# A change to a kernel

A Trainium2 kernel in raw Bass. Each change is traced through the code before it is run; then its result is given, and at the end why.

## The inputs

From the reference program:

~~~python
D_MODEL = 2048
BATCH = 1
SEQ = 256
DEPTH = 2
CHUNK = 64
N_MIXERS = 2
N_A = (DEPTH + N_MIXERS - 1) // N_MIXERS
N_B = DEPTH // N_MIXERS
NORM_EPS = 1e-6
SGU_BLOCK = 128
SGU_WIDTH = 2 * D_MODEL
SGU_GROUPS = 16
SGU_GROUP_DIM = SGU_WIDTH // SGU_GROUPS
MLA_HEADS = 16
Q_LORA_RANK = 448
KV_LORA_RANK = 512
QK_NOPE_DIM = 128
QK_ROPE_DIM = 64
V_HEAD_DIM = 128
MLA_WIDTH = MLA_HEADS * V_HEAD_DIM
ROPE_THETA = 10000.0
Q_BLOCK = 128
N_MIXERS_2 = 3
HEAD_DIM = 64
ROPE_DIM = HEAD_DIM // 4
ROPE_THETA_2 = 500000.0
NORM_EPS_2 = 1e-5
A_HEADS = D_MODEL // HEAD_DIM
A_KV_HEADS = A_HEADS // 8
A_GROUP = A_HEADS // A_KV_HEADS
A_WIDTH = A_HEADS * HEAD_DIM
A_KV_WIDTH = A_KV_HEADS * HEAD_DIM
A_IN = 2 * A_WIDTH + 2 * A_KV_WIDTH
A_WINDOW = 128
A_QBLOCK = 128
B_HEADS = D_MODEL // HEAD_DIM
B_KV_GROUPS = 4
B_GROUP = B_HEADS // B_KV_GROUPS
B_WIDTH = B_HEADS * HEAD_DIM
B_KV_WIDTH = B_KV_GROUPS * HEAD_DIM
B_N_BRANCH = 3
CMP_BLOCK = 32
CMP_STRIDE = 16
SLC_BLOCK = 64
def setup_inputs(seed=0):
    out = dict(first_inputs(seed))
    for name, value in second_inputs(seed + 1).items():
        if name != "x":
            out[name + "_2"] = value
    return out
def setup_inputs(seed=0):
    import zlib
    import numpy as np
    out = dict(_drawn_inputs(seed))
    spreads = {}
    factors = {'ada_b': 2.928,
     'sgu_norm_g': 5.804,
     'sgu_b_s': 4.799,
     'mla_q_norm_g': 8.0,
     'mla_kv_norm_g': 3.65,
     'norm_w_2': 8.0,
     'final_norm_w_2': 7.806,
     'a_sinks_2': 4.903,
     'b_cmp_k_pos_2': 8.0,
     'b_cmp_v_pos_2': 16.032}
    for name, (base, spread) in spreads.items():
        noise = np.random.default_rng([zlib.crc32(name.encode()), seed]).standard_normal(out[name].shape)
        drawn = base * np.exp(spread * noise) if base else spread * noise
        out[name] = __import__('jax').numpy.asarray(drawn.astype(out[name].dtype))
    for name, factor in factors.items():
        out[name] = (out[name] * factor).astype(out[name].dtype)
    return out
~~~

## The kernel

This version passes the check below. Parts that the changes do not touch are left out, as marked.

~~~python
from contextlib import ExitStack
import numpy as np
import concourse.bass as bass
from concourse import mybir
from concourse.alu_op_type import AluOpType as ALU
F32 = mybir.dt.float32
F32R = mybir.dt.float32r
I32 = mybir.dt.int32
ACT = mybir.ActivationFunctionType
AX = mybir.AxisListType.X
ds = bass.ds
P = 128
S = 256
TB = S // P
D = 2048
KT = D // P
NB = 512
CHUNK_KT = 4
SPLIT_KT = 2
RING = 4
SCPB = KT // SPLIT_KT
LEAD = RING - 1
# ... lines 23 to 41 left out
ADA_C = 512
ADA_N = D // ADA_C
# ... lines 44 to 84 left out
def build(nc, T, stages=STAGES):
    es = ExitStack()
    with es:
# ... lines 88 to 169 left out
        rope_t = [take(TB * HPP * 32) for _ in range(4)]
        krT = take(S)
        q_sb = [take(TB * HPP * QKD).rearrange("p (t n) -> p t n", t=TB) for _ in range(2)]
# ... lines 173 to 177 left out
        prob = [take(SCW) for _ in range(HPP)]
        probT = [take(SCW) for _ in range(HPP)]
# ... lines 180 to 226 left out
        sums2 = [sm(TB * HG) for _ in range(3)]
# ... lines 228 to 242 left out
        proj_free = sem("proj_free")
        ada_full = [sem(f"ada_full{j}") for j in range(4)]
        ada_used = sem("ada_used")
        acc_zero = sem("acc_zero")
        acc_init = sem("acc_init")
        cols_done = sem("cols_done")
        aff_ready = sem("aff_ready")
        gate_rows = sem("gate_rows")
        gate_read = sem("gate_read")
# ... lines 252 to 263 left out
        v_norm = sem("v_norm")
# ... lines 265 to 272 left out
        yT_done = sem("yT_done")
# ... lines 274 to 348 left out
        chunk_base, block_base, chunks_per, split_base, whole_base = {}, {}, {}, {}, {}
        c_at = b_at = s_at = 0
        for name, blocks, chunks, split in (
                ("sgu_v", 8, SCPB, 1), ("sgu_uz", 16, SCPB, 1), ("sgu_out", 4, 2 * SCPB, 1),
# ... lines 353 to 356 left out
            chunk_base[name], block_base[name], chunks_per[name], split_base[name] = c_at, b_at, chunks, s_at
# ... lines 358 to 363 left out
        def x_final(idx, b):
            if idx <= 2:
                return x_blk, 4 * (idx - 1) + b + 1
            return proj_free, block_base[("a_out", "b_out")[idx - 3]] + b + 1
        more_after = {"sgu_out": stages >= 2, "mla_out": stages >= 3, "a_out": stages >= 4}
# ... lines 369 to 376 left out
        CREDIT = {"ptc_act": 1, "ptc_dve": 1, "ogc_done": 1, "og_done": 1, "ada_used": ADA_N, "pt_done": 2, "pv_done": 1,
# ... lines 378 to 382 left out
        def group_splits(places, m, g, split_chunk, last, tail_too):
            def split_at(where):
                if last or (where == "tail" and not tail_too):
                    return
                for i in places[m.branches].get(where, ()):
                    split_chunk(f"{m.name}_q", SCPB * (g + 1), 2 + LEAD + i)
# ... lines 389 to 391 left out
        def _(sp):
# ... lines 393 to 401 left out
            def raw_chunk(name, c, src, slot, first=False):
                if not first:
# ... lines 404 to 406 left out
            def stream(name, n0, n1, w, col0, cpb=SCPB, width=NB):
# ... lines 408 to 412 left out
                else:
                    with sp.Fori(n0, n1) as i:
                        body(i)
            w_in = T["sgu_w_in"][0]
            for j in range(RING):
                raw_chunk("sgu_v", j, w_in[j * 256:(j + 1) * 256, SGU_W:SGU_W + NB], j, first=True)
            def ada0_tile(t, us, first=False):
                for u in us:
                    for m in range(2):
                        q = 2 * u + m
                        if not first:
# ... lines 424 to 426 left out
            ada0_tile(0, range(2), first=True)
            with sp.Fori(1, KT // 2) as t:
# ... lines 429 to 434 left out
            def uz_block(n):
# ... lines 436 to 439 left out
                for part in range(2):
# ... lines 441 to 445 left out
                    for j in range(SCPB):
                        raw_chunk("sgu_uz", 2 * SCPB * n + part * SCPB + j,
                                  w_in[j * 256:(j + 1) * 256, ds(part * 2 * SGU_W + n * NB, NB)], j % RING)
            uz_block(0)
            with sp.Fori(1, 8) as n:
                uz_block(n)
            stream("sgu_out", 0, 4, T["sgu_w_out"][0], 0, cpb=2 * SCPB)
            if stages >= 2:
                stream("mla_in", 0, 6, T["mla_w_in"][0], 0)
                with sp.Fori(0, 4) as i:
# ... lines 456 to 479 left out
                sp.dma_start(w2v, T["b_cmp_v_w2_2"][0].rearrange("(k p) n -> p k n", p=P)).then_inc(w2_in, 16)
                stream("b_q", 0, 4, w, 0)
                stream("b_out", 0, 4, T["b_w_out_2"][0], 0)
            if stages < 5:
                sp.wait_ge(*x_final(stages, 3))
            for tb in range(TB):
                if stages == 5:
                    sp.wait_ge(out_ready, tb + 1)
                sp.dma_start(T["out"][0][tb * P:(tb + 1) * P, :], (x_sb if stages < 5 else y_sb)[:, tb, :]
                             ).then_inc(out_in, 16)
            sp.wait_ge(out_in, 16 * TB)
        ADA_STAGES = ((0, 2 * D, 1), (1, 0, 0), (1, D, 1), (1, 2 * D, 0))
        @block.gpsimd
        def _(pool):
            pool.memset(ones[:, :], 1.0).then_inc(ones_set, 1)
            def ada_chunks(stage, t):
                layer, col, _ = ADA_STAGES[stage]
                T_ = t + KT * stage
                for j in range(ADA_N):
                    if not (isinstance(T_, int) and T_ == 0):
                        pool.wait_ge(ada_used, ADA_N * T_ + (j + 1))
                    pool.dma_start(ada_buf[:, j, :],
                                   T["ada_w"][layer][ds(t * P, P), col + j * ADA_C:col + (j + 1) * ADA_C]
                                   ).then_inc(ada_full[j], 16)
            zeroed = [0]
            def init_acc(half, layer, col):
                acc = ada_acc[:, half * D:(half + 1) * D]
                pool.memset(acc, 0.0).then_inc(acc_zero, 1)
                zeroed[0] += 1
                pool.wait_ge(acc_zero, zeroed[0])
                pool.dma_start(acc[0:1, :], T["ada_b"][layer:layer + 1, col:col + D]).then_inc(acc_init, 16)
# ... lines 511 to 518 stand in the diff
                    pool.wait_ge(gate_rows, 4)
# ... lines 520 to 526 stand in the diff
            if stages >= 2:
                pool.wait_ge(proj_free, block_base["sgu_out"] + 4)
                pool.dma_start(gate_g[:, :], T["post_g"][1:2, :].to_broadcast([P, D])).then_inc(postg_in, 16)
            if stages >= 4:
                for j in range(RING):
                    pool.wait_ge(w1_used, j + 1)
                    pool.dma_start(w1_ring[:, j], T["b_cmp_v_w1_2"][0][j * 512:(j + 1) * 512, :]
                                   .rearrange("(k p) n -> p k n", p=P)).then_inc(w1_full[1][j], 16)
            if stages >= 5:
                pool.wait_ge(w_used, block_done("b_q", NKV - 1))
                pool.dma_start(last_gain, T["final_norm_w_2"].rearrange("(a n) -> a n", a=1).to_broadcast([P, D])
                               ).then_inc(gain_in, 16)
        N_NORMS = min(stages + 1, 5)
        @block.tensor
        def _(pe):
            pe.wait_ge(consts_in, 32)
            pe.wait_ge(ones_set, 1)
            def gemm_k(k, hi, lo, bank, name, c, n_k=KT, width=NB, norm=None):
                j = k // SPLIT_KT
                if k % SPLIT_KT == 0:
                    pe.wait_ge(lo_done, c + (split_base[name] + j + 1))
                    if norm is not None:
                        pe.wait_ge(xT_free[j % 2], norm * KT // 4 + j // 2 + 1)
                w_hi, w_lo = (split_ring[:, j % RING, e, k % SPLIT_KT, 0:width] for e in range(2))
                for tb in range(TB):
                    out = ps[:, bank + tb, 0:width]
                    pe.matmul(out, hi(k, tb), w_hi, start=(k == 0), stop=False)
                    pe.matmul(out, hi(k, tb), w_lo, start=False, stop=False)
                    mm = pe.matmul(out, lo(k, tb), w_hi, start=False, stop=(k == n_k - 1))
                if k % SPLIT_KT == SPLIT_KT - 1:
                    mm.then_inc(w_used, 1)
                    if norm is not None and j + 2 < KT // 2:
                        norm_transpose(norm, j + 2)
            def gemm_split(hi, lo, bank, name, c, n_k=KT, width=NB, norm=None):
                for k in range(n_k):
                    gemm_k(k, hi, lo, bank, name, c, n_k, width, norm)
# ... lines 563 to 565 left out
            yT_parts = (parts((yT_hi, yT_hi))[0],
# ... lines 567 to 581 left out
            def ada_columns(n_cols, acc_lo, at):
                for f in range(n_cols):
                    mm = pe.matmul(ps[:, 4, at + f:at + f + 1], ada_acc[:, acc_lo + f * P:acc_lo + (f + 1) * P],
                                   ones[:, 0:1], start=True, stop=True)
                return mm
# ... lines 587 to 591 left out
            ada_columns(2 * KT, 0, 0).then_inc(cols_done, 1)
            norm_start(0)
            def v_blocks(i, first=False):
                for u in range(2):
                    if not first:
                        pe.wait_ge(proj_free, 2 * i + u - 1)
                    gemm_split(*hT_parts, 2 * u, "sgu_v", 2 * SCPB * i + SCPB * u, norm=0 if first and not u else None)
            v_blocks(0, first=True)
            with pe.Fori(1, 4) as i:
                v_blocks(i)
            pe.wait_ge(ada_used, CREDIT["ada_used"] + ADA_N * KT)
            for bank in range(2):
                pe.wait_ge(xT_free[bank], KT // 4)
            gate_row_sums(D)
            def mix(n):
                pe.wait_ge(wcur_done, n + 1)
                for tb in range(TB):
                    for g in range(GPB):
                        mm = pe.matmul(ps[:, 4 + tb, g * SGU_GD:(g + 1) * SGU_GD], w_cur[:, g, :],
                                       v_sb[:, tb, ds(n * NB + g * SGU_GD, SGU_GD)], start=True, stop=True)
                mm.then_inc(mix_done, 1)
            def y_transposes(n):
                pe.wait_ge(y_done, n + 1)
                if not (isinstance(n, int) and n == 0):
                    pe.wait_ge(yT_done, n)
                for tb in range(TB):
                    for k in range(NB // P):
                        mm = pe.transpose(ps[:, 6 + tb, k * P:(k + 1) * P], y_t[:, tb, k * P:(k + 1) * P], ident)
                mm.then_inc(yt_done, 1)
            def uz(n, first=False):
                b0 = block_base["sgu_uz"]
                if not first:
                    pe.wait_ge(proj_free, b0 + 2 * n - 1)
# ... lines 625 to 649 stand in the diff
                        if not first:
                            pe.wait_ge(proj_free, block_base[name] + 2 * i + u - 1)
                        gemm_split(*hT_parts, 2 * u, name, 2 * SCPB * i + SCPB * u, norm=1 if first and not u else None)
                norm_start(1)
                pe.wait_ge(proj_free, block_base["mla_in"])
                in_blocks("mla_in", 0, first=True)
                with pe.Fori(1, 3) as i:
                    in_blocks("mla_in", i)
                pe.wait_ge(ada_used, CREDIT["ada_used"] + 4 * KT * ADA_N)
                pe.wait_ge(aff_ready, 2)
                for bank in range(2):
                    pe.wait_ge(xT_free[bank], 2 * KT // 4)
                gate_row_sums(0)
                pe.wait_ge(c_normed, 1)
                pe.wait_ge(proj_free, block_base["mla_heads"])
                pe.wait_ge(gate_read, 8)
                for k in range(4):
                    for tb in range(TB):
                        at = (k % 2) * S + tb * P
                        pe.transpose(ps[0:QL_P, 6 + k // 2, at:at + P], craw[:, tb, k * QL_P:(k + 1) * QL_P], ident)
                        pe.transpose(ps[:, 4 + k // 2, at:at + P],
                                     craw[:, tb, QL + k * P:QL + (k + 1) * P], ident)
                for tb in range(TB):
                    mm = pe.transpose(ps[0:ROPE, 2, tb * P:(tb + 1) * P], craw[:, tb, QL + KVL:QL + KVL + ROPE], ident)
                mm.then_inc(cT_turned, 1)
                pe.wait_ge(cT_act, 1)
                pe.wait_ge(cT_dve, 1)
                c0, b0 = chunk_base["mla_heads"], block_base["mla_heads"]
                def q_gemm(pair, par):
                    for k in range(4):
                        gemm_k4(k, cqT, 0, pair, 2 * par, HPP * QKD, QL_P)
# ... lines 681 to 694 left out
                def heads(i, par, last=False):
# ... lines 696 to 698 left out
                    pe.wait_ge(ptc_act, CREDIT["ptc_act"] + p)
                    pe.wait_ge(ptc_dve, CREDIT["ptc_dve"] + p)
# ... lines 701 to 711 left out
                    pe.wait_ge(ogc_done, CREDIT["ogc_done"] + p)
# ... lines 713 to 720 left out
                    pe.wait_ge(og_done, CREDIT["og_done"] + p)
# ... lines 722 to 733 left out
                        pe.wait_ge(exp_done, 2 * p + h + 1)
                        for b in range(3):
                            mm = pe.transpose(ps[:, 6 + h, b * P:(b + 1) * P], prob[h][:, b * P:(b + 1) * P], ident)
                        mm.then_inc(pt_done, 1)
                    if not last:
                        kv_gemm(nxt, nxt[1], (0, 1))
                    pe.wait_ge(ptc_act, CREDIT["ptc_act"] + p + 1)
                    pe.wait_ge(ptc_dve, CREDIT["ptc_dve"] + p + 1)
                    for h in range(HPP):
                        v = lambda tb: kv_sb[par][:, tb, h * S + NOPE:(h + 1) * S]
                        at = h * S
                        pe.matmul(ps[:, 4, at:at + P], probT[h][:, 0:P], v(0), start=True, stop=True)
                        pe.matmul(ps[:, 4, at + P:at + 2 * P], probT[h][:, P:2 * P], v(0), start=True, stop=False)
                        mm = pe.matmul(ps[:, 4, at + P:at + 2 * P], probT[h][:, 2 * P:3 * P], v(1),
                                       start=False, stop=True)
                    mm.then_inc(pv_done, 1)
                    if not last:
                        kv_gemm(nxt, nxt[1], (2, 3))
                    pe.wait_ge(og_done, CREDIT["og_done"] + p + 1)
                    for h in range(HPP):
                        for tb in range(TB):
                            at = h * S + tb * P
                            mm = pe.transpose(ps[:, 5, at:at + P], og[:, tb, h * VH:(h + 1) * VH], ident)
                    mm.then_inc(ogt_done, 1)
                q_gemm((0, 0), 0)
                kv_gemm((0, 0), 0)
                with pe.Fori(0, 3) as i:
                    for par in range(2):
                        heads(i, par)
                heads(3, 0)
                heads(3, 1, last=True)
# ... lines 765 to 774 stand in the diff
            def kvz(m):
                name = m.name
                if m.branches == 1:
                    gemm_split(*hT_parts, 0, "a_kvz", 0, norm=2)
                    z_name, z_at = "a_kvz", 1
                else:
                    b0 = block_base["b_kv"]
                    for b in range(4):
                        if b >= 2:
                            pe.wait_ge(proj_free, b0 + b - 1)
                        gemm_split(*hT_parts, 2 * (b % 2), "b_kv", SCPB * b, width=NB if b < 3 else 96,
                                   norm=None if b else 3)
                    z_name, z_at = "b_z", 0
                b0 = block_base[z_name] + z_at
                def z_blocks(i, us=range(2)):
                    for u in us:
                        b = 2 * i + u
                        pe.wait_ge(proj_free, b0 + b - 1)
                        gemm_split(*hT_parts, 2 * ((z_at + u) % 2), z_name, SCPB * (b + z_at))
                z_blocks(0)
                for br in range(m.branches):
                    pe.wait_ge(m.kdup, br + 1)
                    if br:
                        pe.wait_ge(m.kT_act, br)
                        pe.wait_ge(m.kT_dve, br)
                    for g in range(NKV):
                        for tb in range(TB):
                            at = (g % 2) * S + tb * P
                            mm = pe.transpose(ps[:, 4 + g // 2, at:at + P], k_dup[br][:, tb, g * P:(g + 1) * P], ident)
                    mm.then_inc(m.k_turned, 1)
                if m.branches == 2:
                    for c in range(2):
# ... lines 807 to 843 left out
            def groups(m):
                name, NU = m.name + "_q", m.units
                b0 = block_base[name]
# ... lines 847 to 882 left out
                def first_queries(g):
                    pe.wait_ge(proj_free, b0 + g)
                    for k in range(tail):
                        gemm_k(k, *hT_parts, 0, name, SCPB * g)
                def group(g, last=False, tail_too=True):
                    k_next = [tail]
                    def next_queries(where):
                        for _ in range(0 if last else fill.get(where, 0)):
                            gemm_k(k_next[0], *hT_parts, 0, name, SCPB * (g + 1))
# ... lines 892 to 951 left out
                for k in range(KT):
                    gemm_k(k, *hT_parts, 0, name, 0)
# ... lines 954 to 960 left out
                with pe.Fori(0, NKV - 2) as g:
# ... lines 962 to 965 left out
            for m, idx in ((ma, 2), (mb, 3)):
                if m is not None:
                    norm_start(idx)
                    pe.wait_ge(proj_free, block_base["a_kvz" if idx == 2 else "b_kv"])
# ... lines 970 to 975 left out
        def _(act):
# ... lines 977 to 997 left out
            def split_chunk(name, c, j):
                g, slot = chunk_base[name], j % RING
                act.wait_ge(raw_full[slot], filled_at(split_base[name], c, j))
                if not (isinstance(c, int) and g + c + j < RING):
                    act.wait_ge(w_used, c + (g + j - RING + 1))
                act.activation(split_ring[:, slot, 0], raw_ring[:, slot], ACT.Copy).then_inc(hi_done, 1)
            def splits(name, c, n=SCPB, more=True, start=LEAD):
                for j in range(start, LEAD + n if more else n):
                    split_chunk(name, c, j)
            def hT_copies(idx, name):
                if idx < 2:
                    act.wait_ge(aff_ready, idx + 1)
                for kp in range(KT // 2):
# ... lines 1011 to 1020 left out
                    if kp >= 2:
                        split_chunk(name, 0, kp + 1)
# ... lines 1023 to 1025 left out
            for j in range(LEAD):
                split_chunk("sgu_v", 0, j)
            hT_copies(0, "sgu_v")
            def v_blocks(i, first=False):
                for u in range(2):
                    splits("sgu_v", 2 * SCPB * i + SCPB * u, start=HT_NEXT if first and not u else LEAD)
# ... lines 1032 to 1034 left out
            v_blocks(0, first=True)
            with act.Fori(1, 4) as i:
# ... lines 1037 to 1044 left out
            def uz(n, first=False):
                b0 = block_base["sgu_uz"]
                splits("sgu_uz", 2 * SCPB * n)
                if not first:
                    act.wait_ge(y_done, n)
                act.wait_ge(w_used, block_done("sgu_uz", 2 * n))
                act.activation(u_t, ps[:, 0:2, :], ACT.Gelu).then_inc(proj_free, 1)
                if not first:
                    y_copies(n - 1)
                splits("sgu_uz", 2 * SCPB * n + SCPB)
                act.wait_ge(w_used, block_done("sgu_uz", 2 * n + 1))
                act.activation(z_t, ps[:, 2:4, :], ACT.Silu).then_inc(proj_free, 1)
            uz(0, first=True)
            with act.Fori(1, 8) as n:
# ... lines 1059 to 1061 left out
            def square_blocks(name):
                n = chunks_per[name]
                for b in range(4):
                    splits(name, n * b, n, more=b < 3 or more_after[name])
# ... lines 1066 to 1072 left out
            square_blocks("sgu_out")
# ... lines 1074 to 1076 left out
            if stages >= 2:
                hT_copies(1, "mla_in")
                for b in range(2):
                    splits("mla_in", SCPB * b, start=LEAD if b else HT_NEXT)
# ... lines 1081 to 1083 left out
                act.wait_ge(proj_free, block_base["mla_in"] + 2)
# ... lines 1085 to 1090 left out
                splits("mla_in", 2 * SCPB)
                root(2 * TB)
                for b in range(4):
                    if b:
                        splits("mla_in", (b + 2) * SCPB, more=b < 3)
# ... lines 1096 to 1103 left out
                c0, b0 = chunk_base["mla_heads"], block_base["mla_heads"]
# ... lines 1105 to 1110 left out
                def heads(i, par, last=False):
# ... lines 1112 to 1127 left out
                    act.wait_ge(pt_done, CREDIT["pt_done"] + 2 * p + 1)
                    act.wait_ge(pv_done, CREDIT["pv_done"] + p)
# ... lines 1130 to 1132 left out
                    act.wait_ge(ogt_done, CREDIT["ogt_done"] + p + 1)
                    act.activation(oT_mla[0][:, ds(HPP * p, HPP), :], ps[:, 5, :].rearrange("p (h s) -> p h s", h=HPP),
                                   ACT.Copy).then_inc(ogc_up, 1)
                act.sem_inc(ptc_act, CREDIT["ptc_act"])
                act.sem_inc(pv_done, CREDIT["pv_done"])
                q_copy(0, 0)
                kv_copy(0, 0)
                with act.Fori(0, 3) as i:
# ... lines 1141 to 1143 left out
                for j in range(LEAD):
                    split_chunk("mla_out", 0, j)
# ... lines 1146 to 1154 left out
            def kvz(m):
                if m.branches == 1:
                    splits("a_kvz", 0, start=HT_NEXT)
# ... lines 1158 to 1160 left out
                else:
                    for b in range(3):
                        splits("b_kv", SCPB * b, start=LEAD if b else HT_NEXT)
# ... lines 1164 to 1171 left out
                    splits("b_kv", 3 * SCPB)
# ... lines 1173 to 1175 left out
                def z_block(b):
                    splits(z_name, SCPB * (b + z_at))
# ... lines 1178 to 1200 left out
            def groups(m):
# ... lines 1202 to 1215 left out
                def group(g, last=False, tail_too=True):
                    split_at = group_splits(SPLIT_ACT, m, g, split_chunk, last, tail_too)
# ... lines 1218 to 1255 left out
                for j in range(LEAD, SCPB + LEAD):
                    if is_b and j == LEAD + SCPB // 2:
                        gelu(1)
                    split_chunk(name, 0, j)
                q_copy(0)
                for j in range(SCPB + LEAD, SCPB + LEAD + 2):
                    split_chunk(name, 0, j)
                with act.Fori(0, NKV - 2) as g:
# ... lines 1264 to 1266 left out
            for m, idx in ((ma, 2), (mb, 3)):
                if m is not None:
# ... lines 1269 to 1274 left out
                    for b in range(4):
                        splits(name, SCPB * b, more=b < 3 or more_after.get(name, False))
# ... lines 1277 to 1281 left out
        def _(dve):
# ... lines 1283 to 1309 left out
            def split_chunk(name, c, j):
                slot = j % RING
                dve.wait_ge(hi_done, c + (split_base[name] + j + 1))
                dve.tensor_tensor(split_ring[:, slot, 1], raw_ring[:, slot], split_ring[:, slot, 0].bitcast(F32),
                                  ALU.subtract).then_inc(lo_done, 1)
            def splits(name, c, n=SCPB, more=True, between=(), start=LEAD):
                between = list(between)
                todo = range(start, LEAD + n if more else n)
                for i, j in enumerate(todo):
                    split_chunk(name, c, j)
                    for _ in range(-(-len(between) // (len(todo) - i))):
                        between.pop(0)()
            def hT_copies(idx, name):
                for kp in range(KT // 2):
# ... lines 1324 to 1340 left out
                    if kp >= 2:
                        split_chunk(name, 0, kp + 1)
            def ada_gemv0(t, us, first=False):
                for u in us:
                    for m in range(2):
                        q = 2 * u + m
                        dve.wait_ge(ada0_full[q], 16 * t + 16)
                        if u or not first:
# ... lines 1349 to 1352 left out
            def ada_gemv(stage, t):
                T_, half = t + KT * stage, ADA_STAGES[stage][2]
                def step(j):
                    def run():
                        dve.wait_ge(ada_full[j], 16 * T_ + 16)
                        dve.wait_ge(ada_used, ADA_N * T_ + (j + 1))
                        acc = ada_acc[:, half * D + j * ADA_C:half * D + (j + 1) * ADA_C]
                        dve.scalar_tensor_tensor(out=acc, in0=ada_buf[:, j, :], scalar=cond[:, ds(t, 1)], in1=acc,
                                                 op0=ALU.mult, op1=ALU.add).then_inc(ada_used, 1)
                    return run
                return [step(j) for j in range(ADA_N)]
            dve.wait_ge(consts_in, 32)
            dve.wait_ge(cond_done, 1)
            dve.wait_ge(acc_init, 32)
            dve.wait_ge(acc_zero, 1)
            norm_x(0, EPS1)
            ada_gemv0(0, range(2), first=True)
            with dve.Fori(1, KT // 2) as t:
                ada_gemv0(t, range(2))
            def affine(layer):
                dve.wait_ge(cols_done, layer + 1)
                link(dve.tensor_copy(aff_b, ps[:, 4, 0:KT]))
                dve.scalar_tensor_tensor(out=aff_a, in0=ps[:, 4, KT:2 * KT], scalar=1.0, in1=vec(f"pre_g{layer}"),
                                         op0=ALU.add, op1=ALU.mult).then_inc(aff_ready, 1)
                dve.wait_ge(aff_ready, layer + 1)
            for j in range(LEAD):
                split_chunk("sgu_v", 0, j)
            affine(0)
            hT_copies(0, "sgu_v")
            dve.sem_inc(ada_used, CREDIT["ada_used"])
            dve.wait_ge(acc_init, 48)
            def v_blocks(i, first=False):
                for u in range(2):
                    t = 4 * i + 2 * u
                    splits("sgu_v", 2 * SCPB * i + SCPB * u, start=HT_NEXT if first and not u else LEAD,
                           between=ada_gemv(0, t) + ada_gemv(0, t + 1))
                    dve.wait_ge(proj_free, block_base["sgu_v"] + 2 * i + u + 1)
                    for tb in range(TB):
                        v = dve.bn_stats(bn_st[:, tb, ds(2 * i + u, 1), :],
                                         v_sb[:, tb, ds(i * 2 * NB + u * NB, NB)])
                    v.then_inc(vstat_done, 1)
            v_blocks(0, first=True)
            with dve.Fori(1, 4) as i:
                v_blocks(i)
            dve.wait_ge(vstat_done, 8)
            for tb in range(TB):
                link(dve.bn_aggr(bn_mv[:, 2 * tb:2 * tb + 2], bn_st[:, tb, :, :]))
            dve.tensor_scalar(rms[:, 0:TB], bn_mv.rearrange("p (t c) -> p t c", c=2)[:, :, 1], EPS1, None, ALU.add
# ... lines 1401 to 1409 stand in the diff
                    dve.wait_ge(gate_rows, n0 + q + 1)
                    blk = gate_g[:, q * NB:(q + 1) * NB]
                    dve.tensor_tensor(blk, ps[:, 4 + q, :], blk, ALU.mult).then_inc(gate_read, 1)
                dve.wait_ge(gate_read, n0 + 4)
            gate_gain(0)
            def y_rest(n):
                dve.wait_ge(yt_done, n + 1)
                dve.wait_ge(yT_up, n + 1)
                for tb in range(TB):
                    tok = slice(tb * P, (tb + 1) * P)
                    v = None
                    for a in range(2):
                        v = dve.tensor_tensor(yT_lo[:, ds(n, 1), a, :, tok],
                                              ps[:, 6 + tb, a * S:(a + 1) * S].rearrange("p (n j s) -> p n j s", n=1, j=2),
                                              yT_hi[:, ds(4 * n + 2 * a, 2), tok].bitcast(F32)
                                              .rearrange("p (n j) s -> p n j s", n=1), ALU.subtract)
                v.then_inc(yT_done, 1)
            def uz(n, stage, first=False):
                c = 2 * SCPB * n
                t = 4 * n - KT * (stage - 1)
                g0, g1 = ada_gemv(stage, t) + ada_gemv(stage, t + 1), ada_gemv(stage, t + 2) + ada_gemv(stage, t + 3)
                dve.wait_ge(wcur_in, 16 * n + 16)
                dve.tensor_tensor(w_cur, w_cur,
# ... lines 1433 to 1439 stand in the diff
                dve.wait_ge(g_in, 16 * n + 16)
                if not first:
                    dve.wait_ge(yt_done, n)
                link_at(n, 1, dve.tensor_tensor(y_t, ps[:, 4:6, :],
                                                g_blk.rearrange("p (t n) -> p t n", t=1).to_broadcast([P, TB, NB]),
                                                ALU.mult))
                dve.wait_ge(proj_free, block_base["sgu_uz"] + 2 * n + 1)
                for g in range(GPB):
                    cols = slice(g * SGU_GD, (g + 1) * SGU_GD)
                    v = dve.scalar_tensor_tensor(out=y_t[:, :, cols], in0=y_t[:, :, cols], scalar=b_cur[:, g:g + 1],
                                                 in1=u_t[:, :, cols], op0=ALU.add, op1=ALU.mult)
                link_at(n, 2, v)
                splits("sgu_uz", c + SCPB, between=g1)
                dve.wait_ge(proj_free, block_base["sgu_uz"] + 2 * n + 2)
                dve.tensor_tensor(y_t, y_t, z_t, ALU.mult).then_inc(y_done, 1)
            uz_base = steps[0]
            def link_at(n, k, ins):
                ins.then_inc(dve_step, 1)
                dve.wait_ge(dve_step, uz_base + 3 * n + k + 1)
            dve.wait_ge(acc_init, 64)
            uz(0, 1, first=True)
            with dve.Fori(1, 4) as n:
                uz(n, 1)
            dve.wait_ge(acc_init, 80)
            with dve.Fori(4, 8) as n:
                uz(n, 2)
            steps[0] += 3 * 8
            y_rest(7)
# ... lines 1468 to 1475 stand in the diff
                    blk = slice(b * NB, (b + 1) * NB)
                    dve.tensor_tensor(y[:, :, blk], ps[:, 2 * (b % 2):2 * (b % 2) + 2, :],
                                      gate_g[:, blk].rearrange("p (t n) -> p t n", t=1).to_broadcast([P, TB, NB]),
                                      ALU.mult).then_inc(proj_free, 1)
            copies = [0]
            def post_norm(idx):
                x, y = (x_sb, y_sb) if idx else (x_sgu, y_sgu)
                dve.wait_ge(proj_free, block_base[("sgu_out", "mla_out")[idx]] + 4)
                link(dve.tensor_reduce(rms[:, 0:TB], ysq.rearrange("p (t b) -> p t b", t=TB), AX, ALU.add))
                dve.tensor_scalar(rms[:, 0:TB], rms[:, 0:TB], 1.0 / D, EPS1, ALU.mult, ALU.add).then_inc(ms_done, 1)
                inverse_root()
                if idx == 0:
                    dve.wait_ge(x_back, 16)
                for b in range(4):
                    for tb in range(TB):
                        blk = slice(b * NB, (b + 1) * NB)
# ... lines 1492 to 1499 stand in the diff
                norm_x(1, EPS1)
            if stages >= 2:
                hT_copies(1, "mla_in")
                splits("mla_in", 0, start=HT_NEXT)
                splits("mla_in", SCPB)
                splits("mla_in", 2 * SCPB)
                dve.wait_ge(c_ssq, 2 * TB)
                for m, n in enumerate((QL, KVL)):
                    v = dve.tensor_scalar(rms[:, m * TB:(m + 1) * TB], c_sq[:, m * TB:(m + 1) * TB], 1.0 / n, EPS1,
                                          ALU.mult, ALU.add)
                v.then_inc(ms_done, 1)
                inverse_root(rstd)
                for m, (lo, n) in enumerate(((0, QL), (QL, KVL))):
                    for tb in range(TB):
                        blk = craw[:, tb, lo:lo + n]
                        dve.tensor_scalar(blk, blk, rstd[:, m * TB + tb:m * TB + tb + 1], None, ALU.mult)
                def rope(x1, x2, cos, sin, temps, last_sem):
                    a, b, c, d = temps
                    dve.tensor_tensor(a, x1, cos, ALU.mult)
                    dve.tensor_tensor(b, x2, sin, ALU.mult)
                    dve.tensor_tensor(c, x1, sin, ALU.mult)
                    link(dve.tensor_tensor(d, x2, cos, ALU.mult))
                    dve.tensor_tensor(x1, a, b, ALU.subtract)
                    dve.tensor_tensor(x2, c, d, ALU.add).then_inc(last_sem, 1)
                cos = cst("cos").rearrange("p (t n) -> p t n", t=TB)
                sin = cst("sin").rearrange("p (t n) -> p t n", t=TB)
                kr = craw[:, :, QL + KVL:QL + KVL + ROPE]
                rope(kr[:, :, 0:32], kr[:, :, 32:64], cos, sin,
                     [t[:, 0:TB * 32].rearrange("p (t n) -> p t n", t=TB) for t in rope_t], c_normed)
                for b in range(3, 6):
                    splits("mla_in", SCPB * b, more=b < 5)
# ... lines 1531 to 1536 left out
                b0 = block_base["mla_heads"]
# ... lines 1538 to 1559 left out
                def heads(i, par, last=False):
# ... lines 1561 to 1563 left out
                    for h in range(HPP):
                        dve.wait_ge(scores_done, 2 * p + h + 1)
                        dve.wait_ge(pt_done, CREDIT["pt_done"] + 2 * p + h - 1)
# ... lines 1567 to 1575 left out
                    dve.wait_ge(pt_done, CREDIT["pt_done"] + 2 * p + 2)
                    dve.wait_ge(pv_done, CREDIT["pv_done"] + p)
# ... lines 1578 to 1584 left out
                    dve.wait_ge(pv_done, CREDIT["pv_done"] + p + 1)
                    dve.wait_ge(ogt_done, CREDIT["ogt_done"] + p)
# ... lines 1587 to 1598 left out
                dve.sem_inc(ptc_dve, CREDIT["ptc_dve"])
                dve.sem_inc(og_done, CREDIT["og_done"])
                dve.sem_inc(ogc_done, CREDIT["ogc_done"])
                dve.sem_inc(pt_done, CREDIT["pt_done"])
                dve.sem_inc(ogt_done, CREDIT["ogt_done"])
                rope_q(0, 0, None)
                heads_base[0] = steps[0]
                with dve.Fori(0, 3) as i:
# ... lines 1607 to 1609 left out
                for j in range(LEAD):
                    split_chunk("mla_out", 0, j)
# ... lines 1612 to 1655 left out
            def kvz(m):
                def keys(br):
                    src = raw[br + (m.branches == 2)]
                    dve.wait_ge(proj_free, block_base["a_kvz" if m.branches == 1 else "b_kv"] + br + m.branches)
# ... lines 1660 to 1666 left out
                if m.branches == 1:
                    splits("a_kvz", 0, start=HT_NEXT)
                    keys(0)
                else:
                    splits("b_kv", 0, start=HT_NEXT)
                    splits("b_kv", SCPB)
                    keys(0)
                    splits("b_kv", 2 * SCPB)
                    keys(1)
                    splits("b_kv", 3 * SCPB)
                for b in range(2):
                    splits(z_name, SCPB * (b + z_at))
# ... lines 1679 to 1682 left out
                for b in range(2, 4):
                    splits(z_name, SCPB * (b + z_at))
# ... lines 1685 to 1704 left out
            def groups(m):
                name, NU = m.name + "_q", m.units
                is_b = m.branches == 2
                b0 = block_base[name]
# ... lines 1709 to 1760 left out
                def group(g, last=False, tail_too=True):
                    k_at[0] = 0
                    step = mark(g)
                    split_at = group_splits(SPLIT_DVE, m, g, split_chunk, last, tail_too)
# ... lines 1765 to 1836 left out
                splits(name, 0)
# ... lines 1838 to 1840 left out
                for j in range(SCPB + LEAD, SCPB + LEAD + 2):
                    split_chunk(name, 0, j)
                base[0] = steps[0]
                with dve.Fori(0, NKV - 2) as g:
# ... lines 1845 to 1848 left out
            def residual(m):
                name = f"{m.name}_out"
                for b in range(4):
                    splits(name, SCPB * b, more=b < 3 or more_after.get(name, False))
# ... lines 1853 to 1897 left out
~~~

## The check

Each version is built for the chip and then run in the instruction-level simulator with its race detector on. The run must end, and the outputs must be finite and agree with the reference within bounds. A version can fail by a data race, a semaphore race, a deadlock, NaN or inf, wrong values, a read of memory that it has not written, or a refusal by the build. The simulator fills memory that was never written with NaN and refuses most reads of bytes that still belong to an earlier tile.

## Change 1, to the kernel above

~~~diff
--- before.py
+++ after.py
@@ -511,8 +511,8 @@
             init_acc(0, 0, 0)
             init_acc(1, 0, D)
             pool.dma_start(gate_g[:, :], T["post_g"][0:1, :].to_broadcast([P, D])).then_inc(postg_in, 16)
-            ada_chunks(0, 0)
             for stage, (layer, col, half) in enumerate(ADA_STAGES):
+                ada_chunks(stage, 0)
                 if stage < 2:
                     pool.wait_ge(cols_done, 1)
                 elif stage == 2:
@@ -520,7 +520,7 @@
                 else:
                     pool.wait_ge(cols_done, 2)
                 init_acc(half, layer, col)
-                with pool.Fori(0 if stage else 1, KT) as t:
+                with pool.Fori(1, KT) as t:
                     ada_chunks(stage, t)
             pool.wait_ge(w_used, block_done("sgu_uz", 15))
             pool.dma_start(x_sgu, T["x"][0].rearrange("(t p) n -> p t n", p=P)).then_inc(x_back, 16)
@@ -625,25 +625,34 @@
                 gemm_split(*hT_parts, 0, "sgu_uz", 2 * SCPB * n)
                 if not first:
                     y_transposes(n - 1)
+                else:
+                    pe.wait_ge(v_norm, 1)
+                    pe.wait_ge(gate_read, 4)
                 mix(n)
                 if not first:
                     pe.wait_ge(proj_free, b0 + 2 * n)
                 gemm_split(*hT_parts, 2, "sgu_uz", 2 * SCPB * n + SCPB)
             pe.wait_ge(proj_free, block_base["sgu_uz"])
-            pe.wait_ge(v_norm, 1)
-            pe.wait_ge(gate_read, 4)
             uz(0, first=True)
             with pe.Fori(1, 8) as n:
                 uz(n)
-            y_transposes(7)
-            pe.wait_ge(yT_done, 8)
-            pe.wait_ge(ada_used, CREDIT["ada_used"] + 3 * KT * ADA_N)
-            ada_columns(2 * KT, 0, 0).then_inc(cols_done, 1)
-            pe.wait_ge(proj_free, block_base["sgu_out"])
-            with pe.Fori(0, 2) as i:
-                for u in range(2):
-                    pe.wait_ge(proj_free, block_base["sgu_out"] + 2 * i + max(u - 1, 0))
-                    gemm_split(*yT_parts, 2 * u, "sgu_out", 4 * SCPB * i + 2 * SCPB * u, n_k=2 * KT)
+            pe.wait_ge(proj_free, block_base["sgu_out"] - 1)
+            pe.wait_ge(yT_done, 7)
+            for k in range(2 * KT):
+                if k == 4:
+                    y_transposes(7)
+                if k == KT:
+                    pe.wait_ge(ada_used, CREDIT["ada_used"] + 3 * KT * ADA_N)
+                    ada_columns(2 * KT, 0, 0).then_inc(cols_done, 1)
+                if k == 2 * KT - 4:
+                    pe.wait_ge(yT_done, 8)
+                gemm_k(k, *yT_parts, 0, "sgu_out", 0, n_k=2 * KT)
+            def sgu_out(b, u):
+                pe.wait_ge(proj_free, block_base["sgu_out"] + b - 1)
+                gemm_split(*yT_parts, 2 * u, "sgu_out", 2 * SCPB * b, n_k=2 * KT)
+            sgu_out(1, 1)
+            for u in range(2):
+                sgu_out(2 + u, u)
             if stages >= 2:
                 def in_blocks(name, i, first=False):
                     for u in range(2):
@@ -765,10 +774,9 @@
                 def out_blocks(name, pair):
                     lhs = parts(pair) if len(pair) == 2 else (
                         parts(pair[:1])[0], lambda k, tb: pair[1 + k // 8][:, k, tb * P:(tb + 1) * P])
-                    pe.wait_ge(proj_free, block_base[name])
                     with pe.Fori(0, 2) as i:
                         for u in range(2):
-                            pe.wait_ge(proj_free, block_base[name] + 2 * i + max(u - 1, 0))
+                            pe.wait_ge(proj_free, block_base[name] + 2 * i + u - 1)
                             gemm_split(*lhs, 2 * u, name, 2 * SCPB * i + SCPB * u)
                 pe.wait_ge(ogc_done, CREDIT["ogc_done"] + 8)
                 out_blocks("mla_out", oT_mla)
@@ -1401,9 +1409,11 @@
                               ).then_inc(ms_done, 1)
             inverse_root()
             for tb in range(TB):
+                split_chunk("sgu_uz", 0, LEAD + tb)
                 v = dve.tensor_scalar(v_sb[:, tb, :], v_sb[:, tb, :], bn_mv[:, 2 * tb:2 * tb + 1],
                                       rstd[:, tb:tb + 1], ALU.subtract, ALU.mult)
             v.then_inc(v_norm, 1)
+            split_chunk("sgu_uz", 0, LEAD + 2)
             def gate_gain(n0):
                 dve.wait_ge(postg_in, 16 * (n0 // 4 + 1))
                 for q in range(4):
@@ -1433,7 +1443,7 @@
                                   cst("mask_sgu").rearrange("p (g s) -> p g s", g=1).to_broadcast([P, GPB, P]),
                                   ALU.mult).then_inc(wcur_done, 1)
                 link_at(n, 0, dve.tensor_copy(b_cur, vec("b_s")[:, ds(GPB * n, GPB)]))
-                splits("sgu_uz", c, between=g0)
+                splits("sgu_uz", c, between=g0, start=LEAD + 3 if first else LEAD)
                 if not first:
                     y_rest(n - 1)
                 dve.wait_ge(mix_done, n + 1)
@@ -1468,8 +1478,18 @@
             def copy_blocks(name, y):
                 n = chunks_per[name]
                 for b in range(4):
+                    start = LEAD
+                    if name == "sgu_out" and b == 0:
+                        splits(name, 0)
+                        affine(1)
+                        start += SCPB
+                        for _ in range(2):
+                            split_chunk(name, 0, start)
+                            start += 1
+                        dve.wait_ge(acc_init, 96)
                     splits(name, n * b, n, more=b < 3 or more_after[name],
-                           between=[f for t in range(4) for f in ada_gemv(3, 4 * b + t)] if name == "sgu_out" else ())
+                           between=[f for t in range(4) for f in ada_gemv(3, 4 * b + t)] if name == "sgu_out" else (),
+                           start=start)
                     dve.wait_ge(w_used, block_done(name, b))
                     dve.wait_ge(ysq_done, TB * (copies[0] + 1))
                     copies[0] += 1
@@ -1492,8 +1512,6 @@
                         v = dve.scalar_tensor_tensor(out=x_sb[:, tb, blk], in0=y[:, tb, blk], scalar=rstd[:, tb:tb + 1],
                                                      in1=x[:, tb, blk], op0=ALU.mult, op1=ALU.add)
                     v.then_inc(x_blk, 1)
-            affine(1)
-            dve.wait_ge(acc_init, 96)
             copy_blocks("sgu_out", y_sgu)
             post_norm(0)
             if stages > 1:
~~~

### Trace

1. The hunks, in order.
   - Pool: `ada_chunks(stage, 0)` now precedes each stage's `cols_done`/`gate_rows` wait and `init_acc`. The loop is `Fori(1, KT)`. Touches `ada_buf`, `ada_full`, `ada_used`.
   - PE `uz`: the `v_norm` and `gate_read` waits move behind the first sgu_uz GEMM.
   - PE sgu_out: block 0 is unrolled over k, with `y_transposes(7)` at k=4, `ada_columns` at k=16 and `yT_done` 8 at k=28. Of blocks 1 to 3, only block 2 uses a new `proj_free` value. Banks 0 to 4, 6, 7.
   - PE `out_blocks`: the base wait is dropped and the in-loop wait is `2i+u-1`.
   - DVE: sgu_uz chunks 3, 4 and 5 are split around the v normalisation. `uz(0)` starts at `LEAD + 3`.
   - DVE `copy_blocks`: for sgu_out b=0, `affine(1)` and `acc_init` 96 move inside. The two lines before the call go.

2. Pool prefetch. Can chunk (stage, 0) overwrite data still to be read? The wait is `ada_used >= 4*T_ + j+1`. At stage 1, T_=16, giving 65..68. DVE adds a credit of 4, and step (T_=15, j) brings the count to 4+60+j+1 = 65+j. So slot j was consumed by exactly that step. Stages 2 and 3 need 129..132 and 193..196, by the same arithmetic. Only one DMA per `ada_full[j]` is in flight, because each waits for the consumption of its predecessor. `Fori(1, KT)` plus the prefetch covers t=0..15 once.

3. Can the earlier Pool wait form a cycle with `acc_init`? DVE waits 64 before `uz(0)`. Pool's initialisation for 64 now needs `ada_used` 68, and all 16 stage-0 steps finish in `v_blocks`, before that DVE wait. DVE waits 80 before `Fori(4, 8)`. Pool needs 132, reached by the stage-1 steps t=4n..4n+3 for n=0..3. For 96 Pool needs 196 and `cols_done` 2, and stage-2 steps end inside `uz(7)`. No cycle from these; `cols_done` 2 is followed in step 7.

4. PE `uz(0)` first GEMM without `v_norm`/`gate_read`. It writes banks 0 and 1 (then 2 and 3), guarded by `proj_free >= 8`, all v blocks copied. It reads `hT_parts` and the `split_ring` weights only. The first writer of banks 4 and 5 is `mix(0)`, which also reads `v_sb`; both waits stand directly before it. `y_transposes(0)`, into banks 6 and 7, is later still.

5. DVE splits around the norm. Chunks 0..2 of sgu_uz were split by the last v block. Chunk 3 needs `hi_done`. ACT's chunk 3 waits `w_used >= g+0`, the last v chunk. Chunk 4 waits `g+1` and chunk 5 waits `g+2`, so PE must run uz chunks 0 and 1 before DVE signals `v_norm`. Is PE stuck? Its `v_norm` wait now follows all eight chunks, and `gate_row_sums(D)` waits on `ada_used` 68 and `xT_free`, both earlier in DVE's stream. PE reaches chunks 0 and 1, whose lo halves exist. Had the PE waits stayed where they were, this would have been a cycle; the moved lines break it.
   ACT must leave its root and enter `uz(0)`. DVE passes `inverse_root()` before chunk 3, so the root's `ms_done` has been given. ACT lines 1037 to 1044 are left out; the printed neighbours show no dependence on `v_norm`. SP had already delivered chunks 0..2 of the same part, so any wait at the head of `uz_block(0)`'s part 0 has passed.

6. Index continuity: 3 and 4 in the tb loop, 5 after, then `range(6, 11)` in `uz(0)`. Each chunk is split once. PE needs lo of chunk 6 at k=12; between chunk 5 and chunk 6 DVE waits `postg_in`, `gate_rows` (given by PE before uz), `acc_init` 64 (step 3) and `wcur_in`, besides its own `gate_read` and `dve_step`. The eight g0 steps all pop within five items. `v_sb` is written by `tensor_scalar` after `inverse_root`, and the intervening split touches only the rings.

7. sgu_out block 0 start. The `proj_free` bases are 0, 8 and 24. The wait is 23: the Gelu of uz(7) is the increment to 23 and is the reader of banks 0 and 1. Silu still reads banks 2 and 3, which block 0 does not touch. `yT_done` 7 covers k=0..27, because y_rest(n) fills k=4n..4n+3 and waits `yT_up` n+1 for the hi part. k=28..31 come after `yT_done` 8. ACT and DVE writes for n=7 are disjoint from those reads.
   k=4: `y_transposes(7)` needs `y_done` 8. PE has used chunks 0 and 1 by then, and uz(7)'s `splits(..., c + SCPB)` runs through `LEAD+8`, giving sgu_out chunks 0..2 before `y_done`. DVE then waits `yt_done` 8 and `yT_up` 8 in `y_rest(7)`. PE has issued the transposes, and ACT needed only the uz block 15 product and its own splits. That closes.
   k=16: `ada_used >= 4+192 = 196` is complete in DVE's uz(7).

8. Does `ada_columns` into bank 4 meet a reader? DVE's last read of banks 4 and 5 is y_t in uz(7), before `y_done` 8, which PE waited for at k=4. The start flag clears bank 4 only; the Trainium skill's PSUM page confines the zero region to the output's 2 KiB bank, so the open sums in banks 0 and 1 keep their bits. The same holds for the transposes in banks 6 and 7.

9. DVE `copy_blocks`, b=0. `splits(name, 0)` does chunks 3..10, then `affine(1)` waits `cols_done` 2. PE needs chunks 0..7 to reach k=16, and the lo halves exist to 10. Chunks 11 and 12 need `w_used` of chunks 7 and 8; PE's chunk 8 follows the columns and has its lo. Then `acc_init` 96: Pool sees `cols_done` 2, zeroes half 0 and loads the bias. The columns read both halves, and their last read precedes that memset through `cols_done`. Then `range(13, 19)` with 16 steps: 3,3,3,3,2,2, all popped, t=0..3. b=1 starts at 16+3 = 19, continuous. `affine`'s `link` is static and keeps its order after the uz step count. ACT's splits do not wait on `aff_ready`.

10. Blocks 1 to 3. b=1: banks 2 and 3, `proj_free >= 24`, Silu done. b=2: banks 0 and 1, 25, DVE's copy of block 0, itself after `ysq_done`. b=3: banks 2 and 3, 26. Chunks `2*SCPB*b` = 16, 32, 48 match the old formula.

11. `out_blocks`. i=1: base+1 and base+2, each the block that used those banks. i=0, u=1: base. i=0, u=0: base-1, weaker than before. Could the last mla_heads block still be read in banks 0 and 1? The kv and q copies out of PSUM feed `kv_sb` and `q_sb`, which PE's own last-head matmuls consumed; `ogc_done` credit+8 comes behind those. For a_out and b_out the last query block likewise had to be copied before PE could use it in the last group, though those wait lines (892 to 951) are left out. Nothing printed leaves a reader unordered.

12. Bank 4 after `affine(1)`: PE's next visible writer is `gate_row_sums(0)`, behind `aff_ready` 2. `norm_start(1)` is not printed, but `norm_start(0)` follows `ada_columns` directly with no wait printed between them, which points away from bank 4; its data also needs x, which DVE writes after `affine(1)`. DVE's program order therefore puts the read first.

13. Weighing. No fault was found. The riskiest new accesses are the block 0 matmuls with `proj_free` at 23 and `yT_done` at 7, closed by Gelu being the increment to 23 and by the `yT_done` 8 wait at k=28. The riskiest cycle, chunks 4 and 5 before `v_norm`, is closed by the moved PE waits. The residual doubt is base-1 in `out_blocks`, over omitted lines. The forecast is that the version passes.

Verdict before the run: it passes the check (chance of passing: 88 in 100).

### Result

The version passed the check.

## Why change 1 passed

A near version deadlocked:

~~~text
DeadlockException: Deadlock detected!
simulate(): machine quiescent with 41 timeline(s) still parked — deadlock:
  core 0 I-12238: parked on SemWait { wait: SyncWait { sync_type: semaphore, id: 129, ant_name: Some("acc_init"), wait_mode: sem_ge_imm, wait_value: Some(96), wait_reg: None }, receive_overhead_ns: 11 }
  core 0 I-1421: parked on SemWait { wait: SyncWait { sync_type: semaphore, id: 130, ant_name: Some("cols_done"), wait_mode: sem_ge_imm, wait_value: Some(2), wait_reg: None }, receive_overhead_ns: 35 }
[cut]
~~~

From that version to this one:

~~~diff
--- before.py
+++ after.py
@@ -512,6 +512,6 @@
             init_acc(1, 0, D)
             pool.dma_start(gate_g[:, :], T["post_g"][0:1, :].to_broadcast([P, D])).then_inc(postg_in, 16)
-            ada_chunks(0, 0)
             for stage, (layer, col, half) in enumerate(ADA_STAGES):
+                ada_chunks(stage, 0)
                 if stage < 2:
                     pool.wait_ge(cols_done, 1)
@@ -521,5 +521,5 @@
                     pool.wait_ge(cols_done, 2)
                 init_acc(half, layer, col)
-                with pool.Fori(0 if stage else 1, KT) as t:
+                with pool.Fori(1, KT) as t:
                     ada_chunks(stage, t)
             pool.wait_ge(w_used, block_done("sgu_uz", 15))
@@ -1479,8 +1479,16 @@
                 n = chunks_per[name]
                 for b in range(4):
+                    start = LEAD
+                    if name == "sgu_out" and b == 0:
+                        splits(name, 0)
+                        affine(1)
+                        start += SCPB
+                        for _ in range(2):
+                            split_chunk(name, 0, start)
+                            start += 1
+                        dve.wait_ge(acc_init, 96)
                     splits(name, n * b, n, more=b < 3 or more_after[name],
-                           between=[f for t in range(4) for f in ada_gemv(3, 4 * b + t)] if name == "sgu_out" else ())
-                    if name == "sgu_out" and b == 0:
-                        affine(1)
+                           between=[f for t in range(4) for f in ada_gemv(3, 4 * b + t)] if name == "sgu_out" else (),
+                           start=start)
                     dve.wait_ge(w_used, block_done(name, b))
                     dve.wait_ge(ysq_done, TB * (copies[0] + 1))
@@ -1505,5 +1513,4 @@
                                                      in1=x[:, tb, blk], op0=ALU.mult, op1=ALU.add)
                     v.then_inc(x_blk, 1)
-            dve.wait_ge(acc_init, 96)
             copy_blocks("sgu_out", y_sgu)
             post_norm(0)
~~~

The place most likely to break is the ring of waits around the start of `sgu_out`. PE gives the second `cols_done` only at k = 16, after chunks 0 to 7. Pool gives `acc_init` 96 only after `cols_done` 2. DVE supplies every lo half that PE needs on the way.

In the passing version DVE runs `splits(name, 0)` first, which splits chunks 3 to 10. The last of them needs `w_used` only for chunk 6, so PE reaches k = 16. `affine(1)`, chunks 11 and 12, and `dve.wait_ge(acc_init, 96)` follow.

The near version had `dve.wait_ge(acc_init, 96)` before `copy_blocks("sgu_out", y_sgu)`. Only chunks 0 to 2 were split by then, enough for k = 0 to 5. PE could not reach the columns, Pool could not pass `cols_done` 2, and DVE could not pass 96. The message shows these two waits, I-12238 on `acc_init` 96 and I-1421 on `cols_done` 2. That they are DVE's and Pool's is likely, since it names no engine.

The deciding rule comes from the code: a wait may not precede, in its engine's own stream, work that its increment depends on.

On a chip. No chip run of this version is shown, and a pass in the simulator leaves that open.

The trace in hindsight. The forecast was right. Step 9 decided it: chunks 3 to 10 before `affine(1)`, and 96 only afterwards.

Step 5 is false in "PE must run uz chunks 0 and 1 before DVE signals `v_norm`". Chunks 3 and 4 precede `v.then_inc(v_norm, 1)`, chunk 5 follows it, and chunk 4 waits `g+1`, so only chunk 0 is needed. Step 13 repeats it with "chunks 4 and 5 before `v_norm`". Step 7's "runs through `LEAD+8`" is also false: the last j is 10, `LEAD+7`, though chunks 0..2 of `sgu_out` is right.

Step 5 (SP delivery, ACT's root), step 7 (ACT's copies), step 11 (last reader of banks 0 and 1) and step 12 (`norm_start(1)`) rested partly on left-out lines. The pass settles them for the simulator only.

To carry over. When a matmul block is unrolled so that a signal is given partway through it, count the chunks needed to reach that signal, and check that the engine supplying them has issued all of them before it waits on anything that follows from the signal.
